# A change to a kernel

A Trainium2 kernel in raw Bass. Each change is traced through the code before it is run; then its result is given, and at the end why.

## The inputs

From the reference program:

~~~python
D_MODEL = 1024
BATCH = 1
SEQ = 256
DEPTH = 2
N_MIXERS = 2
N_HEADS = 8
HEAD_DIM = D_MODEL // N_HEADS
DIFF_HALF = HEAD_DIM // 2
MOBA_BLOCK = 256
MOBA_TOPK = 3
Q_BLOCK = 128
D_FF = -(-8 * D_MODEL // (3 * 256)) * 256
N_BUCKETS = 32
MAX_EXACT = N_BUCKETS // 2
MAX_DISTANCE = 2048
N_MOBA_LAYERS = (DEPTH + 1) // 2
N_DIFF_LAYERS = DEPTH // 2
RMS_EPS = 1e-6
NEG_INF = -1e30
DEPTH_2 = 1
D_MIX = D_MODEL
D_POOL = D_MIX // 2
D_LRU = D_MIX - D_POOL
POOL_WINDOWS = (2, 4, 8, 16)
N_POOL_GROUPS = len(POOL_WINDOWS)
POOL_GROUP_WIDTH = D_POOL // N_POOL_GROUPS
LRU_HEADS = 8
LRU_BLOCK = D_LRU // LRU_HEADS
CONV_WIDTH = 4
LRU_C = 8.0
D_FF_2 = 4 * D_MODEL
PLE_DIM = 256
D_IN_PROJ = D_POOL + D_LRU + D_LRU
_drawn_inputs = setup_inputs
def setup_inputs(seed=0):
    out = dict(first_inputs(seed))
    for name, value in second_inputs(seed + 1).items():
        if name != "x":
            out[name + "_2"] = value
    return out
def setup_inputs(seed=0):
    import zlib
    import numpy as np
    out = dict(_drawn_inputs(seed))
    spreads = {}
    factors = {'pool_b_2': 8.0,
     'pool_scale_2': 3.873,
     'conv_b_2': 8.0,
     'gate_a_b_2': 64.0,
     'gate_x_b_2': 64.0,
     'norm_ple_g_2': 36.693,
     'b_ple_gate_2': 200.0}
    for name, (base, spread) in spreads.items():
        noise = np.random.default_rng([zlib.crc32(name.encode()), seed]).standard_normal(out[name].shape)
        drawn = base * np.exp(spread * noise) if base else spread * noise
        out[name] = __import__('jax').numpy.asarray(drawn.astype(out[name].dtype))
    for name, factor in factors.items():
        out[name] = (out[name] * factor).astype(out[name].dtype)
    return out
~~~

## The kernel

This version passes the check below. Parts that the changes do not touch are left out, as marked.

~~~python
import math
from contextlib import ExitStack
import numpy as np
import concourse.bass as bass
from concourse import mybir
F32 = mybir.dt.float32
F32R = mybir.dt.float32r
BF16 = mybir.dt.bfloat16
ACT = mybir.ActivationFunctionType
ALU = mybir.AluOpType
AX_X = mybir.AxisListType.X
P = 128
D = 1024
KT = D // P
S = 256
ST = S // P
HALF_D = D // 2
DEPTH = 2
HEADS = 8
HD = D // HEADS
HALF = HD // 2
# ... lines 22 to 34 left out
LRU_BLOCK = 64
# ... lines 36 to 42 left out
FF_CHUNKS = D_FF // 256
# ... lines 44 to 54 left out
SH_A, SC_A, G_A, SH_F, SC_F, G_F = range(6)
# ... lines 56 to 58 left out
MISC = 3
FF_ACC = [4, 5, 6, 7]
OP_ACC = [[0, 1, 4, 7], [1, 2, 4, 7]]
FF_FIRST = [acc[0:2] for acc in OP_ACC]
# ... lines 63 to 65 left out
QK_TOKENS, QK_TURNED = [4, 5], [6, 7]
LRU_TOKENS, LRU_TURNED, RSTD_BANK = [2, 3], [4, 5], 6
UP_TOKENS, UP_TURNED = [0, 3], [1, 0]
# ... lines 69 to 79 stand in the diff
R_NORM, R_MIX, R_MLP, R_PLE, R_CONV_W, R_CONV_B, R_GA_B, R_GX_B, R_L, R_POOL_B, R_POOL_S = (
    0, 64, 72, 80, 88, 104, 108, 112, 116, 120, 124)
N_VECTORS = 11
N_LATE = 6
LRUC_STEPS = 17
FIRST_TWO = (SC_A, SH_A)
ADA = [(0, FIRST_TWO[m // 4], m % 4, (m + 1) % 3, m // 4) for m in range(8)]
ADA += [(0, G_A + c3, kp, c3, c3) for kp in range(4) for c3 in range(3)]
ADA += [(l, g, kp, j % 3, SLOT_COLS if l else SLOT_GF) for j, (l, g, kp) in enumerate(
    [(l, g, kp) for i, later in enumerate(FFN_MODS)
     for l, g, kp in [(1, later, kp) for kp in range(4)] + [(0, G_F, i)]] + [(0, G_F, 3)])]
ADA += [(1, g, kp, (kp + 1) % 2, slot) for g, slot in ((G_A, SLOT_GA), (SC_F, SLOT_COLS), (G_F, SLOT_GF)) for kp in range(4)]
# ... lines 92 to 98 stand in the diff
    return sum(ADA[i][3] == ADA[m][3] for i in range(FIRST_MODS, m + 1))
def ada_last(m):
    return max(i for i in range(m) if ADA[i][3] == ADA[m][3])
TWO_LOADS = [first + h for first in (FFN[0], ATTN[1], FFN[1]) for h in range(2)]
class Slab:
    def __init__(self, first):
        self.first = first
    def __add__(self, k):
        return Slab(self.first + k)
    @property
    def raw_place(self):
        return self.first % RAW
    @property
    def loads(self):
        return sum(2 if i in TWO_LOADS else 1 for i in range(self.raw_place, self.first + 1, RAW))
    @property
    def place(self):
        return self.first % RING
    @property
    def bank(self):
        return self.first % 3
    def plus(self, k):
        return self.first + k
# ... lines 122 to 137 left out
def build(nc, x, c, rel_bias, ada_w, ada_b, norm_g, moba_w_qkv, moba_w_o, diff_w_qkv, diff_w_o, diff_lambda,
# ... lines 139 to 141 left out
    V, A, T, G = nc.vector, nc.scalar, nc.tensor, nc.gpsimd
# ... lines 143 to 145 left out
    with ExitStack() as ctx:
# ... lines 147 to 156 left out
        yg = sb("yg", [P, ST, D])
        grow = sb("grow", [P, D])
        h_hi = sb("h_hi", [P, KT, S], F32R)
        h_lo = sb("h_lo", [P, KT, S], F32R)
# ... lines 161 to 167 left out
        bias = sb("bias", [P, HEADS, S])
# ... lines 169 to 172 left out
        ident = sb("ident", [P, P])
        ones = sb("ones", [P, P])
        ones_r = sb("ones_r", [P, P], F32R)
        zeros = sb("zeros", [P, 512], BF16)
        diag = sb("diag", [P, ST, P])
        c_act = sb("c_act", [P, KT])
        mods = sb("mods", [P, 12, KT])
        gain = sb("gain", [P, 4, KT])
# ... lines 181 to 209 left out
        def hidden_parts(chunk):
            at = slice(4 + 2 * (chunk - 1), 6 + 2 * (chunk - 1))
# ... lines 212 to 228 left out
        mult = gate_r
# ... lines 230 to 237 left out
        up = yg[:].rearrange("p a b -> p (a b)")[:, 0:CT * (PADW + S)].rearrange("p (t s) -> p t s", t=CT)
# ... lines 239 to 241 left out
        bias_row = yg[:, 0]
        ps = ctx.enter_context(nc.psum_tensor("ps", [P, 8, 512], F32))
        def half(c):
            return slice(c * HALF_D, (c + 1) * HALF_D)
        def tokens(t):
# ... lines 247 to 252 stand in the diff
        slab_hi, slab_lo, slab_done = sem("slab_hi"), sem("slab_lo"), sem("slab_done")
        front_hi, front_lo = sem("front_hi"), sem("front_lo")
        first_mods = [sem(f"first_mods_{i}") for i in range(FIRST_MODS)]
        ada_loaded = [sem(f"ada_loaded_{i}") for i in range(ADA_RING)]
        ada_acc, ada_reduced, mod_ready, gain_ready = (
            sem(n) for n in ("ada_acc", "ada_reduced", "mod_ready", "gain_ready"))
# ... lines 259 to 273 left out
        xs_ready, diag_ready, turned, t_ready, t_act_ready, hi_ready, h_ready = (
            sem(n) for n in ("xs_ready", "diag_ready", "turned", "t_ready", "t_act_ready", "hi_ready", "h_ready"))
# ... lines 276 to 282 left out
        pt_done, pt_ready, pv_done, o_hi_ready, o_ready = (
            sem(n) for n in ("pt_done", "pt_ready", "pv_done", "o_hi_ready", "o_ready"))
# ... lines 285 to 311 left out
        def wait_acc(engine, a, t, c, slab):
            if t == 1 and c == 1:
                engine.wait_ge(slab_done, slab + 1)
# ... lines 315 to 327 left out
        def on_all(v, at):
            return bass.AP(v.tensor, at, [[0, P], [1, D]])
        block = ctx.enter_context(nc.Block())
        @block.sync
        def _(sp):
            def load(n, src, parts):
# ... lines 334 to 343 stand in the diff
                for g in range(2):
                    src = w.rearrange("(h k p) n -> p h k n", p=P, k=4)[:, h, :, g * second:g * second + 256]
                    sp.dma_start(as_halves(raw[:, n.raw_place])[:, :, g * 256:(g + 1) * 256], src)                        .then_inc(slab_loaded[n.raw_place], 16)
            sp.dma_start(rowsA[0:ROW_C, :], ada_b.rearrange("l (t p) -> (l t) p", p=P)).then_inc(rowsA_loaded, 16)
            sp.dma_start(rowsA[ROW_C:ROW_C + KT, :], row_tiles(c[0])).then_inc(rowsA_loaded, 16)
            sp.dma_start(rowsA[ROW_SUBLN:ROWS_A, :], diff_subln_g).then_inc(rowsA_loaded, 16)
            sp.dma_start(rel_rows[:], rel_bias).then_inc(rel_loaded, 16)
            def first_mod(m):
                if m == 6:
                    sp.wait_ge(ada_acc, summed(1))
                sp.dma_start(first_mod_place(m), rows(ada_w[0][:, ds(ADA[m][1] * D, D)], ADA[m][2])).then_inc(first_mods[m], 16)
            first_mod(0)
            first_mod(1)
            sp.dma_start(xt[:], x[0].rearrange("(t p) d -> p t d", p=P)).then_inc(x_loaded, 16)
# ... lines 358 to 371 left out
            for r, n, src in vectors:
                sp.dma_start(rowsB[r:r + n, :], src).then_inc(rows_loaded, 16)
# ... lines 374 to 396 left out
            sp.wait_ge(diag_zero, 1)
            late = [(p_in, p_2[0, 0].rearrange("(t p) d -> p t d", p=P)),
                    (small_w[:, 2], pool_w_2[0].rearrange("g c d -> c g d"))]
            for g, w in enumerate((gate_a_w_2, gate_x_w_2)):
                for hh in range(2):
                    at = slice(hh * LRU_BLOCK, (hh + 1) * LRU_BLOCK)
                    late.append((small_w[at, g, :, at], w[0].rearrange("(t h) i j -> h i t j", h=2)[hh]))
            assert len(late) == N_LATE
            for dst, src in late:
                sp.dma_start(dst, src).then_inc(late_loaded, 16)
# ... lines 407 to 423 left out
            sp.wait_ge(mix_ready, 2)
            sp.dma_start(grow[:], on_all(norm_final_g_2, 0)).then_inc(final_row_loaded, 16)
            sp.dma_start(brow, on_all(b_ple_gate_2, 0)).then_inc(brow_loaded, 16)
# ... lines 427 to 431 left out
            for n, (t, hc) in enumerate(BY_TILE):
                sp.wait_ge(out_ready, n + 1)
                sp.dma_start(out[0, t * P:(t + 1) * P, half(hc)], out_tok[:, t, half(hc)]).then_inc(stored, 16)
            sp.wait_ge(stored, 16 * 4)
        @block.gpsimd
        def _(pool):
            def load_ada(m):
# ... lines 439 to 441 left out
                pool.wait_ge(ada_acc, summed(max(ada_last(m) + 1, min(m - 2, FIRST_MODS))))
                pool.dma_start(ada_place(place), rows(ada_w[l][:, ds(g * D, D)], kp)).then_inc(ada_loaded[place], 16)
            def load_gate_rows(b):
                l, k, g = b // 2, 1 + 2 * (b % 2), (G_A, G_F)[b % 2]
                pool.wait_ge(h_ready, 4 * (b + 1))
                pool.wait_ge(ada_acc, summed(ADA_GA if b else ADA_LATER))
# ... lines 448 to 451 left out
            G.memset(ident[:], 0.0).then_inc(ident_step, 1)
# ... lines 453 to 465 left out
            pool.wait_ge(ada_acc, summed(FIRST_MODS))
            pool.dma_start(bias[:], bass.AP(line_dram.tensor, 0, [[1, P], [LINE, HEADS], [1, S]])).then_inc(bias_loaded, 16)
# ... lines 468 to 470 left out
            for m in range(FIRST_MODS, len(ADA)):
                if m == FIRST_MODS + 2:
                    pool.wait_ge(h_ready, 4)
                elif m == ADA_LATER + 2:
                    pool.wait_ge(h_ready, 8)
# ... lines 476 to 482 left out
        def _(pe):
            def three(out_ap, hi_s, lo_s, hi_m, lo_m, start, stop):
                T.matmul(out_ap, hi_s, hi_m, start=start, stop=False, skip_group_check=True)
                T.matmul(out_ap, hi_s, lo_m, start=False, stop=False, skip_group_check=True)
                return T.matmul(out_ap, lo_s, hi_m, start=False, stop=stop, skip_group_check=True)
            def col_slab(n, bank=None, meanwhile=None, z=None):
# ... lines 489 to 511 stand in the diff
                        cs = slice(o * P, o * P + P)
                        last = three(ps[:, bank, o * S:(o + 1) * S], wh[:, k, cs], wl[:, k, cs],
                                     h_hi[:, k], h_lo[:, k], k == 0 and o == 0, k == KT - 1)
                    if meanwhile and k == 2:
                        meanwhile()
                last.then_inc(slab_done, 1)
# ... lines 518 to 551 stand in the diff
                for k in range(KT):
                    if k == KT // 2:
                        pe.wait_ge(slab_lo, n.plus(1))
                    for t in range(ST):
                        last = three(ps[:, n.bank, t * 256:(t + 1) * 256], h_hi[:, k, tokens(t)],
                                     h_lo[:, k, tokens(t)], wh[:, k], wl[:, k], k == 0 and t == 0, k == KT - 1)
                    if meanwhile and k in meanwhile:
                        meanwhile[k]()
                last.then_inc(slab_done, 1)
            def row_part(n, banks, parts, t, c, first, stop):
                hi, lo = parts
                wh, wl = as_rows(w_hi[:, n.place]), as_rows(w_lo[:, n.place])
                for k in range(2):
                    if (t, c) == (0, 0):
                        pe.wait_ge((front_lo, slab_lo)[k], n.plus(1))
                    last = three(ps[:, banks[2 * t + c]], hi[:, k, tokens(t)], lo[:, k, tokens(t)],
# ... lines 568 to 582 stand in the diff
                        last = row_part(n, banks, parts, t, c, False, False)
                        if t == 1 and c == 1:
                            last.then_inc(slab_done, 1)
                        if meanwhile and (t, 0, c) == at:
                            meanwhile()
# ... lines 588 to 595 left out
                last.then_inc(slab_done, 1)
            def reduce_mods(bank, slots):
                for s, slot in enumerate(slots):
                    for t in range(KT):
                        last = T.matmul(ps[:, bank, s * KT + t:s * KT + t + 1], ada_sum[:, slot, t * P:(t + 1) * P],
                                        ones[:, 0:1], start=True, stop=True)
                last.then_inc(ada_reduced, 1)
            def spread_row(banks, b):
                pe.wait_ge(gate_lo_ready, 2 * b + 2)
                for c in range(2):
                    hi, lo = gate_split(b, c)
# ... lines 607 to 620 stand in the diff
                    fs = slice((4 * c + f) * P, (4 * c + f + 1) * P)
                    last = T.transpose(ps[:, TURN[z][2 * t + c], f * P:(f + 1) * P], xt[:, t, fs], ident[:])
                last.then_inc(turned, 1)
# ... lines 624 to 630 stand in the diff
            def turn_raw(z, t):
                for c in range(2):
                    pe.wait_ge(x_ready, 4 * (z - 1) + 2 * t + c + 1)
# ... lines 634 to 643 left out
            T.transpose(ps[:, 0, 0:ROWS_A], rowsA[0:ROWS_A, :], ident[0:ROWS_A, 0:ROWS_A]).then_inc(tab_turned, 1)
# ... lines 645 to 651 left out
            def direct(bank, m, ks, first):
                pe.wait_ge(first_mods[m], 16)
                for k in ks:
# ... lines 655 to 661 stand in the diff
                for t in range(KT):
# ... lines 663 to 670 stand in the diff
            for t, c in BY_HALF:
# ... lines 672 to 681 stand in the diff
                units = 1 + l
                def turn_probs(pairs, banks):
                    pe.wait_ge(p_ready, pairs)
                    for hh in range(2):
                        u, b = hh * units, banks[hh]
                        T.transpose(ps[:, b, 0:P], prob[:, u, S:S + P], ident[:])
                        T.transpose(ps[:, b, P:2 * P], prob[:, u, 0:P], ident[:])
                        last = T.transpose(ps[:, b, 2 * P:3 * P], prob[:, u, P:2 * P], ident[:])
                    last.then_inc(pt_done, 1)
                def attend(pairs):
                    pe.wait_ge(qkv_out, pairs * 3)
                    v = qkv[:, 2]
                    pe.wait_ge(pt_ready, pairs)
                    if l:
                        pe.wait_ge(o_ready, pairs - 1)
                    for hh in range(2):
                        hs = slice(hh * HD, hh * HD + HD)
                        if l == 0:
                            T.matmul(ps[:, MISC, hh * S:(hh + 1) * S], v[:, 0, hs], pt[:, hh, 0:S],
                                     start=True, stop=False, skip_group_check=True)
                            last = T.matmul(ps[:, MISC, hh * S + P:(hh + 1) * S], v[:, 1, hs], pt[:, hh, S:S + P],
                                            start=False, stop=True, skip_group_check=True)
                        else:
                            early, late = (ps[:, MISC, hh * S + t * P:hh * S + (t + 1) * P] for t in range(ST))
                            T.matmul(early, pt[:, hh, 0:P], v[:, 0, hs], start=True, stop=True, skip_group_check=True)
                            T.matmul(late, pt[:, hh, P:2 * P], v[:, 0, hs], start=True, stop=False,
                                     skip_group_check=True)
                            last = T.matmul(late, pt[:, hh, 2 * P:3 * P], v[:, 1, hs], start=False, stop=True,
                                            skip_group_check=True)
                    last.then_inc(pv_done, 1)
# ... lines 712 to 755 left out
                n = Slab(OPROJ[l])
                def heads(j):
                    return o_hi[:, 2 * j:2 * j + 2], o_lo[:, 2 * j:2 * j + 2]
# ... lines 759 to 770 stand in the diff
                    reduce_mods(2, (1, 2))
                else:
                    reduce_mods(0, (SLOT_COLS,))
                    turn_heads(PAIRS)
# ... lines 775 to 780 stand in the diff
                    last = T.matmul(to, ada_lo[:, ts], ones_r[:, 0:2], start=False, stop=True, skip_group_check=True)
                    if t == KT - 1:
                        last.then_inc(ada_reduced, 1)
                def down(n, chunks, parts, meanwhile=None):
                    pe.wait_ge(hid_lo_ready, chunks)
                    row_slab(n, FF_ACC, hidden_parts(parts), chunks == base + 1, meanwhile)
# ... lines 787 to 790 left out
                base = FF_CHUNKS * l
# ... lines 792 to 795 left out
                pe.wait_ge(hid_ready, base + 1)
# ... lines 797 to 803 left out
                for chunk in range(2, FF_CHUNKS - 1):
                    n = Slab(FFN[l] + 3 * chunk - 1)
                    gate_up(n, base + chunk)
                    if chunk == FF_CHUNKS - 2:
                        pe.wait_ge(mod_ready, 7)
                        spread_row((FF_FREE[l], MISC), 2 * l + 1)
                    turns = l == 0 and chunk in TURN_CHUNKS
                    if turns:
# ... lines 812 to 818 stand in the diff
                pe.wait_ge(hid_lo_ready, base + chunk)
                row_last_two(n + 2, FF_ACC, hidden_parts((chunk - 1) % 2), hidden_parts(chunk % 2),
                             lambda: pe.wait_ge(hid_lo_ready, base + chunk + 1),
# ... lines 822 to 883 left out
            for t, c in BY_TILE:
                last = row_part(n, PROJ_BANKS, (o_hi[:, 0:2], o_lo[:, 0:2]), t, c, True, True)
                last.then_inc(slab_done if (t, c) == (1, 1) else acc_done, 1)
            turn_raw(6, 0)
            turn_raw(6, 1)
            def gate_part(n, j, t):
                wh, wl = as_halves(w_hi[:, n.place]), as_halves(w_lo[:, n.place])
                for k in range(4):
                    if t == 0 and k % 2 == 0:
                        pe.wait_ge((front_lo, slab_lo)[k // 2], n.plus(1))
# ... lines 894 to 899 left out
            pe.wait_ge(h_ready, 4 * 6 + 1)
            gate_part(n, 0, 0)
            pe.wait_ge(h_ready, 4 * 6 + 3)
            gate_part(n, 0, 1).then_inc(slab_done, 1)
            pe.wait_ge(h_ready, 4 * 6 + 4)
            gate_part(n + 1, 1, 0).then_inc(gate_done, 1)
            gate_part(n + 1, 1, 1).then_inc(slab_done, 1)
# ... lines 907 to 909 left out
            gate_part(n + 2, 2, 1).then_inc(slab_done, 1)
            gate_part(n + 3, 3, 1).then_inc(slab_done, 1)
        @block.scalar
        def _(act):
            def split_hi(n):
# ... lines 915 to 917 left out
                if n.first >= RING:
                    act.wait_ge(slab_done, n.plus(1 - RING))
                A.activation(w_hi[:, n.place, FRONT], raw[:, n.raw_place, FRONT], ACT.Copy).then_inc(front_hi, 1)
                A.activation(w_hi[:, n.place, BACK], raw[:, n.raw_place, BACK], ACT.Copy).then_inc(slab_hi, 1)
            def y_square(b, a, banks, slab, t, c):
                wait_acc(act, a, t, c, slab)
                if 4 * b + 2 * t + c > 1:
                    act.wait_ge(ysq_done, 4 * b + 2 * t + c - 1)
                A.activation(junk[c], ps[:, banks[2 * t + c]], ACT.Square, accum_out=ssy[:, b, t, c:c + 1])\
                    .then_inc(ysq_done, 1)
            def y_root(b, t):
                act.wait_ge(y_var, 2 * b + t + 1)
                act.wait_ge(ysq_done, 4 * b + 2 * t + 2)
                A.activation(rmsy[:, b, t:t + 1], ssy[:, b, t, 1:2], ACT.Sqrt, bias=vary[:, b, t:t + 1],
                             scale=1.0 / D).then_inc(y_rms, 1)
            def x_square(z, t, c):
# ... lines 934 to 939 left out
                else:
                    left, of = h_part(h_lo, t, c), xt[:, t, half(c)].rearrange("p (f s) -> p f s", f=4)
                A.activation(left, of, ACT.Square, accum_out=ssx[:, z, t, c:c + 1]).then_inc(xsq_done, 1)
            def x_root(z, t):
                act.wait_ge(x_var, 2 * z + t + 1)
                act.wait_ge(xsq_done, 4 * z + 2 * t + 2)
# ... lines 946 to 960 stand in the diff
            def gate_hi(b):
                act.wait_ge(ada_acc, summed(GATE_PART[b] + 1))
                if b == 1:
                    act.wait_ge(ada_reduced, 7)
                elif b == 3:
                    act.wait_ge(slab_done, OPROJ[1] + KT // 2)
                for c in range(2):
                    A.activation(gate_split(b, c)[0], ada_sum[:, ADA[GATE_PART[b]][4], half(c)], ACT.Copy)\
                        .then_inc(gate_hi_ready, 1)
            def y_squares(b, a, banks, slab, t):
                for c in range(2):
                    y_square(b, a, banks, slab, t, c)
                y_root(b, t)
# ... lines 974 to 977 left out
            def post_norm(b, a, banks, slab, gains, gains_done, shift):
                z = b + 1
# ... lines 980 to 994 stand in the diff
                else:
                    act.wait_ge(slab_done, n.plus(2))
                A.activation(junk[t], ps[:, banks[t]], ACT.Copy).then_inc(tok_ready, 1)
            act.wait_ge(tab_ready, 1)
            A.activation(c_act[:], tabA[:, ROW_C:ROW_C + KT], ACT.Silu).then_inc(c_ready, 1)
            act.wait_ge(const_ready, 3)
            A.activation(ones_r[:], ones[:], ACT.Copy)
# ... lines 1002 to 1018 left out
            for l in range(DEPTH):
                units = 1 + l
                def exps(pairs):
                    act.wait_ge(s_negmax, pairs)
                    for u in range(2 * units):
                        A.activation(prob[:, u, 0:S], prob[:, u, 0:S], ACT.Exp, bias=maxes[:, 0, u:u + 1],
                                     accum_out=sums[:, 0, u:u + 1])
                        last = A.activation(prob[:, u, S:S + P], prob[:, u, S:S + P], ACT.Exp,
                                            bias=maxes[:, 1, u:u + 1], accum_out=sums[:, 1, u:u + 1])
                    last.then_inc(s_exp, 1)
                def copy_turned(pairs, banks):
                    act.wait_ge(pt_done, pairs)
                    both = slice(banks[0], banks[1] + 1, banks[1] - banks[0])
                    A.activation(pt[:].rearrange("p h (b s) -> p h b s", b=3),
                                 ps[:, both, 0:LINE].rearrange("p h (b s) -> p h b s", b=3)[:, :, :, ::-1], ACT.Copy)\
                        .then_inc(pt_ready, 1)
                def heads_out(pairs, j, at):
                    act.wait_ge(pv_done, pairs)
                    if l == 0:
                        A.activation(o_hi[:, at], ps[:, MISC], ACT.Copy).then_inc(o_hi_ready, 1)
# ... lines 1039 to 1046 left out
                def heads_hi(j, at):
                    act.wait_ge(head_turned, j)
                    A.activation(o_hi[:, at], ps[:, MISC], ACT.Copy, scale=subln[:, 0:1]).then_inc(o_hi_ready, 1)
                def queries_out(banked):
                    A.activation(qkv[:, 0].rearrange("p h (t s) -> p (h t) s", t=ST),
                                 banked.rearrange("p (u s) -> p u s", u=2 * ST)[:, :, ::-1], ACT.Copy,
                                 scale=(HALF if l else HD) ** -0.5).then_inc(qkv_out, 1)
                def values_out(n):
                    act.wait_ge(slab_done, n.plus(1))
                    A.activation(qkv[:, 2], ps[:, n.bank], ACT.Copy).then_inc(qkv_out, 1)
# ... lines 1057 to 1124 left out
                base = FF_CHUNKS * l
# ... lines 1126 to 1188 left out
            for t in range(CT):
                A.activation(xb[:, t], ul[:, t, 0:S], ACT.Identity, bias=tabB[:, R_CONV_B + t:R_CONV_B + t + 1],
                             scale=tabB[:, R_CONV_W + t:R_CONV_W + t + 1]).then_inc(conv_first, 1)
# ... lines 1192 to 1213 left out
            for t in range(CT):
                last = A.activation(pool_d[:, t], ps[:, 4 + t // 2, (t % 2) * S:(t % 2) * S + S], ACT.Identity,
                                    bias=pool_bs[:, t:t + 1], scale=tabB[:, R_POOL_S + t:R_POOL_S + t + 1])
# ... lines 1217 to 1299 left out
            for t in range(ST):
                act.wait_ge(xsq_done, 4 * 7 + 3 + t)
                A.activation(rmsx[:, 7, t:t + 1], ssx[:, 7, t, 1:2], ACT.Sqrt, bias=varx[:, 7, t:t + 1],
                             scale=1.0 / D).then_inc(x_rms, 1)
        @block.vector
        def _(dve):
# ... lines 1306 to 1311 left out
            def back(n):
                if n.first >= N_SLABS:
                    return
                dve.wait_ge(slab_hi, n.plus(1))
                V.tensor_tensor(w_lo[:, n.place, BACK], raw[:, n.raw_place, BACK],
                                w_hi[:, n.place, BACK].bitcast(F32), ALU.subtract).then_inc(slab_lo, 1)
# ... lines 1318 to 1320 left out
            def ada(m):
                _, _, kp, place, slot = ADA[m]
                if m < FIRST_MODS:
                    buffer = first_mod_place(m)
                    dve.wait_ge(first_mods[m], 16)
                else:
                    buffer = ada_place(place)
                    dve.wait_ge(ada_loaded[place], 16 * ada_turn(m))
                for k in range(2):
                    if (m, k) in BY_TENSOR:
                        continue
                    scalar = c_act[:, 2 * kp + k:2 * kp + k + 1]
                    if kp == 0 and k == 0:
                        V.tensor_scalar(ada_sum[:, slot], buffer[:, k], scalar, None, ALU.mult).then_inc(ada_acc, 1)
                    else:
                        dve.wait_ge(ada_acc, summed(m, k))
                        V.scalar_tensor_tensor(out=ada_sum[:, slot], in0=buffer[:, k], scalar=scalar,
                                               in1=ada_sum[:, slot], op0=ALU.mult, op1=ALU.add)\
                            .then_inc(ada_acc, 1)
# ... lines 1340 to 1345 left out
            def mod(g, sums):
                V.tensor_tensor(mods[:, g], sums, tabA[:, g * KT:(g + 1) * KT], ALU.add).then_inc(mod_ready, 1)
            def gain_of(i, mods_done):
# ... lines 1349 to 1351 left out
                V.scalar_tensor_tensor(out=gain[:, i], in0=mods[:, g], scalar=1.0, in1=tabB[:, row:row + KT],
                                       op0=ALU.add, op1=ALU.mult).then_inc(gain_ready, 1)
# ... lines 1354 to 1374 left out
            def x_update(b, t):
                dve.wait_ge(y_rstd, 2 * b + t + 1)
                dve.wait_ge(y_gained, 4 * b + 2 * t + 2)
                for c in range(2):
                    V.scalar_tensor_tensor(out=xt[:, t, half(c)], in0=yg[:, t, half(c)], scalar=rsy[:, b, t:t + 1],
                                           in1=xt[:, t, half(c)], op0=ALU.mult, op1=ALU.add).then_inc(x_ready, 1)
            def x_inverse(z, t):
                dve.wait_ge(xsq_done, 4 * z + 2 * t + 1)
                V.tensor_scalar(varx[:, z, t:t + 1], ssx[:, z, t, 0:1], 1.0 / D, EPS, ALU.mult, ALU.add)\
# ... lines 1384 to 1387 left out
                for c in range(2):
                    V.tensor_scalar(yg[:, t, half(c)], xt[:, t, half(c)], rsx[:, z, t:t + 1], None, ALU.mult)\
# ... lines 1390 to 1399 stand in the diff
                g = tabB[:, row + 4 * c:row + 4 * c + 4].rearrange("p (f o) -> p f o", o=1).to_broadcast([P, 4, P])
                V.tensor_tensor(turned_tile(t, c), ps[:, TURN[z][2 * t + c]].rearrange("p (f s) -> p f s", f=4), g,
                                ALU.mult).then_inc(t_ready, 1)
            def lo_part(z, unit, t, c):
                dve.wait_ge(hi_ready, 4 * z + unit + 1)
                V.tensor_tensor(h_part(h_lo, t, c), turned_tile(t, c), h_part(h_hi, t, c).bitcast(F32),
# ... lines 1406 to 1413 stand in the diff
                y_gain(b, banks, 0, 0)
                y_gain(b, banks, 0, 1)
                y_inverse(b, 0)
                x_update(b, 0)
                x_inverse(z, 0)
                y_variance(b, 1)
# ... lines 1420 to 1432 stand in the diff
                return ps[:, n.bank].rearrange("p (o s) -> p o s", o=2)
            V.memset(ones[:], 1.0).then_inc(const_ready, 1)
            V.memset(zeros[:], 0.0).then_inc(const_ready, 1)
# ... lines 1436 to 1441 left out
            for m in range(4):
                ada(m)
            dve.wait_ge(ident_step, 2)
# ... lines 1445 to 1450 stand in the diff
            dve.wait_ge(tab_turned, 2)
            V.tensor_copy(tabB[:], ps[:, 2, 0:P]).then_inc(tab_ready, 1)
            ada(7)
            dve.wait_ge(tab_ready, 2)
            gain_of(0, 1)
            front(Slab(0))
            dve.wait_ge(ada_reduced, 2)
            mod(SH_A, ps[:, 1, 0:KT])
# ... lines 1459 to 1468 stand in the diff
            def lambda_sum():
                dve.wait_ge(lam_exp, 1)
                V.tensor_tensor(lam_s[:, 0:1], lam_s[:, 3:4], lam_s[:, 2:3], ALU.subtract).then_inc(lam_step, 1)
                dve.wait_ge(lam_step, 3)
                V.tensor_scalar(neg_lam[:], lam_s[:, 0:1], -LAMBDA_INIT, None, ALU.add).then_inc(lam_step, 1)
# ... lines 1474 to 1495 left out
            for l in range(DEPTH):
# ... lines 1497 to 1631 left out
                base = FF_CHUNKS * l
# ... lines 1633 to 1938 left out
~~~

## The check

Each version is built for the chip and then run in the instruction-level simulator with its race detector on. The run must end, and the outputs must be finite and agree with the reference within bounds. A version can fail by a data race, a semaphore race, a deadlock, NaN or inf, wrong values, a read of memory that it has not written, or a refusal by the build. The simulator fills memory that was never written with NaN and refuses most reads of bytes that still belong to an earlier tile.

## Change 1, to the kernel above

~~~diff
--- before.py
+++ after.py
@@ -69,11 +69,9 @@
 PROJ_BANKS = [0, 1, 2, 3]
 GATE_BANKS = [0, 1, 2, 3]
 TURN = [[4, 5, 6, 7], [2, 3, 5, 6], [0, 1, 2, 3], [0, 3, 5, 6], [0, 1, 4, 5], [1, 2, 4, 5], [4, 5, 6, 7]]
-WARM = {1: 1, 2: 4, 3: 2}
 BY_TILE = [(0, 0), (0, 1), (1, 0), (1, 1)]
 BY_HALF = [(0, 0), (1, 0), (0, 1), (1, 1)]
-Z_NEED = {0: (2, 4)}
-T_BASE = [0, 2, 4, 6, 8, 12, 16]
+T_BASE = [0, 2, 6, 10, 14, 18, 22]
 ROW_C = 6 * DEPTH * KT
 ROW_SUBLN = ROW_C + KT
 ROWS_A = ROW_SUBLN + 1
@@ -92,7 +90,7 @@
 FIRST_MODS = 8
 TURN_CHUNKS = (3, 5, 8)
 ADA_LATER, ADA_GA, ADA_SCF, ADA_GF = 20, 36, 40, 44
-BY_TENSOR = ((5, 0), (5, 1), (7, 1))
+BY_TENSOR = ((5, 1), (7, 1))
 def summed(m, k=0):
     return 2 * m + k - sum(block < (m, k) for block in BY_TENSOR)
 def ada_turn(m):
@@ -247,6 +245,9 @@
             return slice(t * P, (t + 1) * P)
         def turned_tile(t, c):
             return yg[:, t, half(c)].rearrange("p (f s) -> p f s", f=4)
+        def turned_to(z, t, f):
+            bank, at = (TURN[z][f // 2], f % 2) if 0 < z < 4 else (TURN[z][2 * t + f // 4], f % 4)
+            return ps[:, bank, at * P:(at + 1) * P]
         def h_part(h, t, c):
             return h[:, 4 * c:4 * c + 4, tokens(t)]
         slab_loaded = [sem(f"slab_loaded_{i}") for i in range(RAW)]
@@ -334,10 +335,9 @@
                 if n.first >= RAW:
                     sp.wait_ge(slab_lo, n.plus(1 - RAW))
                 else:
+                    sp.wait_ge(ada_acc, summed(n.first + 4))
                     if n.first + 3 == BY_TENSOR[0][0]:
                         sp.wait_ge(direct_done, 1)
-                    else:
-                        sp.wait_ge(ada_acc, summed(n.first + 4))
                 sp.dma_start(parts(raw[:, n.raw_place]), src).then_inc(slab_loaded[n.raw_place], 16)
             def load_two(n, w, h, second):
                 sp.wait_ge(slab_lo, n.plus(1 - RAW))
@@ -489,23 +489,26 @@
                 pe.wait_ge(front_lo, n.plus(1))
                 wh, wl = as_cols(w_hi[:, n.place]), as_cols(w_lo[:, n.place])
                 bank = n.bank if bank is None else bank
-                first = 0
                 if z is not None:
-                    first = 4
-                    pe.wait_ge(hi_ready, 4 * z + Z_NEED[z][0])
-                    for o in range(2):
-                        to, cs = ps[:, bank, o * S:(o + 1) * S], slice(o * P, o * P + P)
-                        for k in range(4):
-                            T.matmul(to, wh[:, k, cs], h_hi[:, k], start=k == 0 and o == 0, stop=False,
-                                     skip_group_check=True)
-                            T.matmul(to, wl[:, k, cs], h_hi[:, k], start=False, stop=False, skip_group_check=True)
-                    pe.wait_ge(h_ready, 4 * z + Z_NEED[z][0])
-                    for o in range(2):
-                        to, cs = ps[:, bank, o * S:(o + 1) * S], slice(o * P, o * P + P)
-                        for k in range(4):
-                            T.matmul(to, wh[:, k, cs], h_lo[:, k], start=False, stop=False, skip_group_check=True)
-                    pe.wait_ge(h_ready, 4 * z + Z_NEED[z][1])
-                for k in range(first, KT):
+                    for c in range(2):
+                        pe.wait_ge(hi_ready, 4 * z + 2 * c + 2)
+                        if c:
+                            pe.wait_ge(slab_lo, n.plus(1))
+                        for o in range(2):
+                            to, cs = ps[:, bank, o * S:(o + 1) * S], slice(o * P, o * P + P)
+                            for k in range(4 * c, 4 * c + 4):
+                                T.matmul(to, wh[:, k, cs], h_hi[:, k], start=k == 0 and o == 0, stop=False,
+                                         skip_group_check=True)
+                                T.matmul(to, wl[:, k, cs], h_hi[:, k], start=False, stop=False, skip_group_check=True)
+                        pe.wait_ge(h_ready, 4 * z + 2 * c + 2)
+                        for o in range(2):
+                            to, cs = ps[:, bank, o * S:(o + 1) * S], slice(o * P, o * P + P)
+                            for k in range(4 * c, 4 * c + 4):
+                                last = T.matmul(to, wh[:, k, cs], h_lo[:, k], start=False, stop=k == KT - 1,
+                                                skip_group_check=True)
+                    last.then_inc(slab_done, 1)
+                    return
+                for k in range(KT):
                     if k == KT // 2:
                         pe.wait_ge(slab_lo, n.plus(1))
                     for o in range(2):
@@ -518,34 +521,27 @@
             def first_two(n, z, banks, turn_second):
                 for t in range(ST):
                     for s in range(2):
-                        if t == 0:
-                            pe.wait_ge(front_lo, n.plus(s + 1))
                         wh, wl = as_halves(w_hi[:, (n + s).place]), as_halves(w_lo[:, (n + s).place])
-                        if s == 0:
-                            pe.wait_ge(hi_ready, 4 * z + 2 * t + 1)
-                            for k in range(4):
-                                if (t, k) == (0, 2):
-                                    pe.wait_ge(slab_lo, n.plus(1))
-                                T.matmul(ps[:, banks[t]], h_hi[:, k, tokens(t)], wh[:, k], start=k == 0, stop=False,
-                                         skip_group_check=True)
-                                T.matmul(ps[:, banks[t]], h_hi[:, k, tokens(t)], wl[:, k], start=False, stop=False,
-                                         skip_group_check=True)
-                            pe.wait_ge(h_ready, 4 * z + 2 * t + 1)
-                            for k in range(4):
-                                last = T.matmul(ps[:, banks[t]], h_lo[:, k, tokens(t)], wh[:, k], start=False, stop=False,
-                                                skip_group_check=True)
-                        else:
-                            pe.wait_ge(h_ready, 4 * z + 2 * t + 2)
-                            for k in range(4):
-                                if (t, k) == (0, 2):
-                                    turn_second()
-                                    pe.wait_ge(slab_lo, n.plus(2))
-                                last = three(ps[:, banks[t]], h_hi[:, 4 + k, tokens(t)], h_lo[:, 4 + k, tokens(t)],
-                                             wh[:, k], wl[:, k], False, k == 3)
+                        pe.wait_ge(hi_ready, 4 * z + 2 * t + s + 1)
+                        for k in range(4):
+                            if t == 0 and k % 2 == 0:
+                                pe.wait_ge((front_lo, slab_lo)[k // 2], n.plus(s + 1))
+                            T.matmul(ps[:, banks[t]], h_hi[:, 4 * s + k, tokens(t)], wh[:, k], start=s == 0 and k == 0,
+                                     stop=False, skip_group_check=True)
+                            T.matmul(ps[:, banks[t]], h_hi[:, 4 * s + k, tokens(t)], wl[:, k], start=False, stop=False,
+                                     skip_group_check=True)
+                        if (t, s) == (0, 1) and z > 3:
+                            turn_second()
+                        pe.wait_ge(h_ready, 4 * z + 2 * t + s + 1)
+                        for k in range(4):
+                            last = T.matmul(ps[:, banks[t]], h_lo[:, 4 * s + k, tokens(t)], wh[:, k], start=False,
+                                            stop=s == 1 and k == 3, skip_group_check=True)
                         if t == 1:
                             last.then_inc(slab_done, 1)
                     if t == 0:
                         last.then_inc(first_done, 1)
+                        if z <= 3:
+                            turn_second()
             def v_slab(n, meanwhile=None):
                 pe.wait_ge(front_lo, n.plus(1))
                 wh, wl = as_cols(w_hi[:, n.place]), as_cols(w_lo[:, n.place])
@@ -568,15 +564,12 @@
                                  wh[:, k, half(c)], wl[:, k, half(c)], first and k == 0, stop and k == 1)
                 return last
             def row_slab(n, banks, parts, first, meanwhile=None):
-                for t, c in BY_TILE:
+                for quarter, (t, c) in enumerate(BY_TILE):
                     last = row_part(n, banks, parts, t, c, first, False)
-                    if meanwhile and (t, c) != (1, 1):
-                        meanwhile(2 * (2 * t + c))
-                        meanwhile(2 * (2 * t + c) + 1)
-                last.then_inc(slab_done, 1)
-                if meanwhile:
-                    meanwhile(6)
-                    meanwhile(7)
+                    if quarter == 3:
+                        last.then_inc(slab_done, 1)
+                    if meanwhile:
+                        meanwhile(quarter)
             def row_last_two(n, banks, parts, parts_next, wait_next, meanwhile=None, at=None):
                 for t in range(ST):
                     for c in range(2):
@@ -607,14 +600,13 @@
                     T.matmul(ps[:, banks[c]], ones_r[:], hi, start=True, stop=False, skip_group_check=True)
                     last = T.matmul(ps[:, banks[c]], ones_r[:], lo, start=False, stop=True, skip_group_check=True)
                 last.then_inc(ada_reduced, 1)
-            def keep_warm(bank, n):
+            def keep_warm(n):
                 for _ in range(n):
-                    T.matmul(ps[:, bank], zeros[:, 0:P], zeros[:], start=True, stop=True, skip_group_check=True)
+                    T.matmul(ps[:, MISC], zeros[:, 0:P], zeros[:], start=True, stop=True, skip_group_check=True)
             def turn_scaled(z, t, c):
                 pe.wait_ge(xs_ready, 4 * z + 2 * t + c + 1)
-                for f in range(4):
-                    fs = slice((4 * c + f) * P, (4 * c + f + 1) * P)
-                    last = T.transpose(ps[:, TURN[z][2 * t + c], f * P:(f + 1) * P], yg[:, t, fs], ident[:])
+                for f in range(4 * c, 4 * c + 4):
+                    last = T.transpose(turned_to(z, t, f), yg[:, t, f * P:(f + 1) * P], ident[:])
                 last.then_inc(turned, 1)
             def turn_plain(z, t, c):
                 for f in range(4):
@@ -624,7 +616,6 @@
             def turn_first(z):
                 for c in range(2):
                     turn_scaled(z, 0, c)
-                keep_warm(WARM[z], 8)
             def turn_second(z):
                 for c in range(2):
                     turn_scaled(z, 1, c)
@@ -655,7 +646,7 @@
                     at = 2 * ADA[m][2] + k
                     for t in range(KT):
                         last = T.matmul(ps[:, bank, t:t + 1], first_mod_place(m)[:, k, t * P:(t + 1) * P],
-                                        c_act[:, at:at + 1], start=first and k == 0 and t == 0, stop=False,
+                                        c_act[:, at:at + 1], start=first and t == 0, stop=False,
                                         skip_group_check=True)
                 last.then_inc(direct_done, 1)
             def direct_end(bank, slot):
@@ -663,8 +654,8 @@
                     last = T.matmul(ps[:, bank, t:t + 1], ada_sum[:, slot, t * P:(t + 1) * P], ones[:, 0:1],
                                     start=False, stop=t == KT - 1, skip_group_check=True)
                 last.then_inc(ada_reduced, 1)
-            pe.wait_ge(ada_acc, summed(3))
-            keep_warm(MISC, 8)
+            pe.wait_ge(ada_acc, summed(2))
+            keep_warm(26)
             pe.wait_ge(ada_acc, summed(4))
             reduce_mods(0, (0,))
             pe.wait_ge(xs_ready, 4)
@@ -672,10 +663,12 @@
                 turn_scaled(0, t, c)
             pe.wait_ge(rows_loaded, 16 * N_VECTORS)
             T.transpose(ps[:, 2, 0:P], rowsB, ident[:]).then_inc(tab_turned, 1)
-            direct(1, 5, range(2), True)
+            direct(1, 5, (1,), True)
+            keep_warm(10)
             direct(1, 7, (1,), False)
             pe.wait_ge(ada_acc, summed(8))
             direct_end(1, 1)
+            keep_warm(10)
             pe.wait_ge(mod_ready, 2)
             pe.wait_ge(tab_ready, 2)
             for l in range(DEPTH):
@@ -759,12 +752,15 @@
                 pe.wait_ge(s_biased, pairs)
                 pe.wait_ge(o_ready, PAIRS * l + 1)
                 row_slab(n, OP_ACC[l], heads(0), True)
-                turn_probs(pairs, (5, 6))
-                pe.wait_ge(pt_ready, pairs)
-                spread_row((5, 6), 2 * l)
-                attend(pairs)
+                def last_attention(quarter):
+                    if quarter == 1:
+                        turn_probs(pairs, (5, 6))
+                    elif quarter == 2:
+                        pe.wait_ge(pt_ready, pairs)
+                        spread_row((5, 6), 2 * l)
+                        attend(pairs)
                 pe.wait_ge(o_ready, PAIRS * l + 2)
-                row_slab(n + 1, OP_ACC[l], heads(1), False)
+                row_slab(n + 1, OP_ACC[l], heads(1), False, last_attention)
                 if l:
                     pe.wait_ge(ada_acc, summed(ADA_GF))
                 if l == 0:
@@ -775,6 +771,9 @@
                 pe.wait_ge(o_ready, PAIRS * l + 3)
                 row_last_two(n + 2, OP_ACC[l], heads(2), heads(3), lambda: pe.wait_ge(o_ready, PAIRS * l + 4))
                 turn_first(2 * l + 1)
+                def reduce_two(quarter):
+                    reduce_tile(2 * quarter)
+                    reduce_tile(2 * quarter + 1)
                 def reduce_tile(t):
                     ts, to = slice(t * P, (t + 1) * P), ps[:, MISC, 2 * t:2 * t + 2]
                     T.matmul(to, ada_hi[:, ts], ones_r[:, 0:2], start=True, stop=False, skip_group_check=True)
@@ -812,7 +811,7 @@
                         i = TURN_CHUNKS.index(chunk)
                         pe.wait_ge(ada_lo_ready, i + 1)
                         pe.wait_ge(mod_ready, i + 4)
-                    down(n + 2, base + chunk, (chunk - 1) % 2, reduce_tile if turns else None)
+                    down(n + 2, base + chunk, (chunk - 1) % 2, reduce_two if turns else None)
                 chunk = FF_CHUNKS - 1
                 n = Slab(FFN[l] + 3 * chunk - 1)
                 gate_up(n, base + chunk)
@@ -946,15 +945,21 @@
                 A.activation(rmsx[:, z, t:t + 1], ssx[:, z, t, 1:2], ACT.Sqrt, bias=varx[:, z, t:t + 1],
                              scale=1.0 / D).then_inc(x_rms, 1)
             def hi_part(z, unit, t, c):
-                act.wait_ge(t_ready, T_BASE[z] + (unit if z > 3 else unit // 2) + 1)
+                act.wait_ge(t_ready, T_BASE[z] + (unit if z else unit // 2) + 1)
                 A.activation(h_part(h_hi, t, c), turned_tile(t, c), ACT.Copy).then_inc(hi_ready, 1)
             def t_modulated(z, unit, t, c, gains, shift):
                 act.wait_ge(turned, 4 * z + unit + 1)
-                for f in range(4):
+                for f in range(2 if z else 0, 4):
                     k = 4 * c + f
-                    last = A.activation(turned_tile(t, c)[:, f], ps[:, TURN[z][2 * t + c], f * P:(f + 1) * P],
-                                        ACT.Identity, bias=mods[:, shift, k:k + 1], scale=gains[:, k:k + 1])
+                    last = A.activation(turned_tile(t, c)[:, f], turned_to(z, t, k), ACT.Identity,
+                                        bias=mods[:, shift, k:k + 1], scale=gains[:, k:k + 1])
                 last.then_inc(t_act_ready, 1)
+            def modulated(z, t, c, gains, shift):
+                unit = 2 * t + c
+                t_modulated(z, unit, t, c, gains, shift)
+                act.wait_ge(t_act_ready, 4 * z - 2 + unit + 1)
+                act.wait_ge(t_ready, T_BASE[z] + unit + 1)
+                A.activation(h_part(h_hi, t, c), turned_tile(t, c), ACT.Copy).then_inc(hi_ready, 1)
             def own_hi_part(count, t, c):
                 act.wait_ge(t_act_ready, count)
                 A.activation(h_part(h_hi, t, c), turned_tile(t, c), ACT.Copy).then_inc(hi_ready, 1)
@@ -980,15 +985,15 @@
                 A.preload_act_table(ACT.Sqrt)
                 y_squares(b, a, banks, slab, 0)
                 x_squares(z, 0)
-                y_squares(b, a, banks, slab, 1)
+                y_square(b, a, banks, slab, 1, 0)
+                y_square(b, a, banks, slab, 1, 1)
                 act.wait_ge(gain_ready, gains_done)
-                t_modulated(z, 1, 0, 1, gains, shift)
-                hi_part(z, 0, 0, 0)
-                own_hi_part(2 * z + 1, 0, 1)
+                modulated(z, 0, 0, gains, shift)
+                y_root(b, 1)
+                modulated(z, 0, 1, gains, shift)
                 x_squares(z, 1)
-                t_modulated(z, 3, 1, 1, gains, shift)
-                hi_part(z, 2, 1, 0)
-                own_hi_part(2 * z + 2, 1, 1)
+                modulated(z, 1, 0, gains, shift)
+                modulated(z, 1, 1, gains, shift)
             def tokens_out(n, banks, t):
                 if t == 0:
                     act.wait_ge(first_done, 2)
@@ -1390,10 +1395,10 @@
                         .then_inc(xs_ready, 1)
             def t_modulated(z, unit, t, c, gains, shift):
                 dve.wait_ge(turned, 4 * z + unit + 1)
-                for f in range(4):
+                for f in range(2 if z else 4):
                     k = 4 * c + f
-                    last = V.tensor_scalar(turned_tile(t, c)[:, f], ps[:, TURN[z][2 * t + c], f * P:(f + 1) * P],
-                                           gains[:, k:k + 1], mods[:, shift, k:k + 1], ALU.mult, ALU.add)
+                    last = V.tensor_scalar(turned_tile(t, c)[:, f], turned_to(z, t, k), gains[:, k:k + 1],
+                                           mods[:, shift, k:k + 1], ALU.mult, ALU.add)
                 last.then_inc(t_ready, 1)
             def t_plain(z, unit, t, c, row):
                 dve.wait_ge(turned, 4 * z + unit + 1)
@@ -1406,8 +1411,8 @@
                                 ALU.subtract).then_inc(h_ready, 1)
             def post_norm(b, banks, gains, gains_done, shift):
                 z = b + 1
-                def turned_part(t):
-                    t_modulated(z, 2 * t, t, 0, gains, shift)
+                def turned_part(unit):
+                    t_modulated(z, unit, *BY_TILE[unit], gains, shift)
                 def low_part(unit):
                     lo_part(z, unit, *BY_TILE[unit])
                 y_variance(b, 0)
@@ -1420,13 +1425,15 @@
                 y_gain(b, banks, 1, 0)
                 dve.wait_ge(gain_ready, gains_done)
                 turned_part(0)
+                turned_part(1)
                 y_gain(b, banks, 1, 1)
+                low_part(0)
                 y_inverse(b, 1)
-                low_part(0)
                 x_update(b, 1)
                 low_part(1)
                 x_inverse(z, 1)
-                turned_part(1)
+                turned_part(2)
+                turned_part(3)
                 low_part(2)
                 low_part(3)
             def bank(n):
@@ -1445,6 +1452,7 @@
             for t in range(ST):
                 x_inverse(0, t)
             ada(4)
+            ada(5)
             dve.wait_ge(ada_reduced, 1)
             mod(SC_A, ps[:, 0, 0:KT])
             ada(6)
@@ -1459,10 +1467,10 @@
             dve.wait_ge(gain_ready, 1)
             dve.wait_ge(mod_ready, 2)
             t_modulated(0, 0, 0, 0, gain[:, 0], SH_A)
-            back(Slab(0))
+            t_modulated(0, 2, 0, 1, gain[:, 0], SH_A)
             lo_part(0, 0, 0, 0)
             lo_part(0, 1, 1, 0)
-            t_modulated(0, 2, 0, 1, gain[:, 0], SH_A)
+            back(Slab(0))
             lo_part(0, 2, 0, 1)
             lo_part(0, 3, 1, 1)
             split_lo(Slab(1))
~~~

### Trace

1. The diff in order.
   - Constants: `WARM` and `Z_NEED` go, and `T_BASE` becomes `[0, 2, 6, 10, 14, 18, 22]`.
   - `BY_TENSOR` loses (5, 0). `turned_to` places the transposes for z 1..3.
   - `load` waits on `ada_acc` for every early slab and keeps `direct_done` for one.
   - `col_slab` gets a separate z path; `first_two` is reordered.
   - `row_slab` calls `meanwhile` once a quarter. `keep_warm` writes only bank 3. `direct` gets a new start flag.
   - The last attention pair moves into `row_slab(n + 1)`; `reduce_two` wraps `reduce_tile`.
   - ACT and DVE each modulate half of every unit for z 1..3, and both `post_norm` orders change. DVE gains `ada(5)` and moves `back(Slab(0))`.

2. `T_BASE` and `t_ready`. For z = 0, DVE calls `t_modulated(0, 0, ...)` and `t_modulated(0, 2, ...)`: two increments, so z = 1 starts at 2. For z = 1, 2, 3, DVE runs `turned_part(0..3)`: four each, giving 6, 10, 14. The old table had steps of 4 from z = 4, and the new one keeps 14, 18, 22. `hi_part` takes `unit if z else unit // 2`; for z = 0, units 0 and 1 need 1 and units 2 and 3 need 2. On ACT, z = 0 leaves `t_act_ready` at 2, the count that the unchanged base formula expects. `4 * z - 2 + unit + 1` gives 3..6, 7..10 and 11..14. The counts agree.

3. `BY_TENSOR = ((5, 1), (7, 1))`. `ada(5)` has kp 1, slot 1. Its k = 0 waits `summed(5, 0)` = 10, reached by five mods of two. It raises the count to 11 = `summed(6)`; `ada(6)` gives 13 = `summed(7)`; `ada(7)` adds one for 14 = `summed(8)`. PE adds blocks (5, 1) and (7, 1) with `direct(1, 5, (1,), True)` and `direct(1, 7, (1,), False)`, so no block is lost or doubled. With ks = (1,) the old start condition `k == 0` would never hold. The new `first and t == 0` clears bank 1's bits once; the Trainium skill's PSUM page says later matmuls without `first_mm` overwrite where the bit is clear, so columns 1..7 start clean.

4. Slab 2's load overwrites the raw buffer tied to mod 5, now read by both DVE and PE. It waits `summed(6)` = 11, which follows DVE's read, and `direct_done` 1, which follows PE's. `direct` still increments once per call. Does the added wait close a cycle? `ada(5)` needs `first_mods[5]` and `ada(4)`, and the direct matmuls already needed that load. No cycle shows.

5. `keep_warm(26)` now starts at `summed(2)` = 4. The `zeros` memset precedes every `ada` on the DVE queue, and ACT's `const_ready` wait is separate. Mods 0 and 1 are complete at 4, behind the memset. The two `keep_warm(10)` calls write bank 3 between groups in banks 1 and 2, and `TURN[0]` is 4..7, so no open group shares a bank with them. Any earlier reader of bank 3 in lines 645 to 651 is not visible.

6. `col_slab` with z. `Z_NEED` had only key 0, so z is 0 and units run by half: units 0, 1 are c = 0 for both t. `hi_ready` 2 then 4 and `h_ready` 2 then 4 match k 0..3 then 4..7. `slab_lo` is awaited before k = 4, as in the general loop. DVE now does `lo_part` 0 and 1 before `back(Slab(0))`; these need only ACT's `hi_ready`, and PE needs `slab_lo` only at c = 1. The old z path began its loop at k = 4, so it never reached `meanwhile` at k == 2; returning early loses nothing.

7. `turned_to` for 0 < z < 4 ignores t: for z = 1, f 0..7 occupy banks 2, 2, 3, 3, 5, 5, 6, 6 for both token tiles. Can `turn_second` overwrite t = 0 columns still being read? It waits `xs_ready` for `x_inverse(z, 1)`. That waits `xsq_done`, incremented by ACT's `x_squares(z, 1)`, which stands after `modulated(z, 0, 1, ...)`. That call waits for `t_act_ready` of unit 1 (all ACT reads of t = 0) and for `t_ready` of unit 1 (all DVE reads of t = 0). Both readers have therefore completed through semaphores before the second transposes start.

8. Bank conflicts during modulation. DVE reads f 0, 1 of a half from `TURN[z][2c]`; ACT reads f 2, 3 from `TURN[z][2c + 1]`. PE fills c = 1's two other banks meanwhile. For z = 1, y banks are 0, 1, 4, 7 and turn banks 2, 3, 5, 6; z = 2 has 4..7 against 0..3; z = 3 has 1, 2, 4, 7 against 0, 3, 5, 6. All are disjoint.

9. t = 0 now uses all four banks, two of them earlier than before. Banks 5 and 6 (z = 1, 3) held the spread gate row. A VectorE instruction may take only one PSUM tensor input, by the PSUM page of the Trainium skill, so `y_gain` cannot read that row beside its accumulator in PSUM; `grow` fits as an SBUF row made from it. Both halves are needed for t = 0's `y_gain`, hence before `xs_ready`. For z = 2, bank 3's reduced mods were covered by `mod_ready`, and its row by the same chain. The lines that make it are left out, but no unsafe reader appears.

10. `yg` holds y, then xs, then the modulated tile. Each half is rewritten only after `turned` for its unit. DVE writes f 0, 1 and ACT f 2, 3, and ACT's Copy waits for both counts. `lo_part` waits `hi_ready`, so it follows both. No race.

11. `post_norm` deadlock. DVE does units 0 and 1, `y_gain(1, 1)`, then `low_part(0)`, needing ACT's first `modulated`; that precedes `y_root(b, 1)`. `y_root` needs `y_variance(b, 1)`, already issued. `y_inverse` and `x_update` follow; `low_part(1)` needs ACT's second `modulated`, whose `t_ready` already exists. Then `x_squares(z, 1)` and `x_inverse(z, 1)` handshake. The queues advance.

12. `first_two`. For z ≤ 3 PE finishes t = 0 using `h_ready` 4z + 2, produced before `x_inverse(z, 1)`, then turns t = 1. Its weight waits cover k = 0 and k = 2 for both s; start is at (s, k) = (0, 0), stop at (1, 3); `slab_done` rises twice and `first_done` once. For z > 3 the turn comes before `h_ready`, and `turn_raw`'s own wait is on `x_ready`. Writes of t = 1 to banks 2, 3, 5, 6 are consumed before `h_ready` 4z + 4, so later users are held.

13. `row_slab`: `reduce_two` covers tiles 0..7 in quarters 0..3, as before. `last_attention` runs the transposes after quarter 1 and the rest after quarter 2; banks 5, 6 and 3 avoid both `OP_ACC` lists. The moved waits matter: `o_ready` `PAIRS * l + 2` and the weights of slab n + 1 now precede the last `turn_probs`. For l = 1, the `attend` before the last already waits `o_ready` 6, so pair 2's output was issued earlier. For l = 0, pair 3 reuses `MISC`, so pair 2's reads are earlier too. If ACT's `split_hi` of that slab stood after `copy_turned` of the last pair, PE and ACT would block each other. Those ACT and DVE lines (1057 to 1124, 1497 to 1631) are left out, so this stays open.

14. No fault follows from the printed lines. The riskiest new access is the shared t = 0 / t = 1 transposition area, closed by the chain from `x_squares(z, 1)` through `xsq_done` and `xs_ready` to `turn_second`. The residual doubt is the split order in step 13. The forecast is a pass.

Verdict before the run: it passes the check (chance of passing: 75 in 100).

### Result

The version passed the check. It also gave the right result on a Trainium2 chip.

## Why change 1 passed

A near version deadlocked:

~~~text
DeadlockException: Deadlock detected!
simulate(): machine quiescent with 43 timeline(s) still parked — deadlock:
  core 0 I-435: parked on SemWait { wait: SyncWait { sync_type: semaphore, id: 119, ant_name: Some("ada_acc"), wait_mode: sem_ge_imm, wait_value: Some(14), wait_reg: None }, receive_overhead_ns: 8 }
  core 0 I-655: parked on SemWait { wait: SyncWait { sync_type: semaphore, id: 119, ant_name: Some("ada_acc"), wait_mode: sem_ge_imm, wait_value: Some(14), wait_reg: None }, receive_overhead_ns: 29 }
[cut]
~~~

From that version to this one:

~~~diff
--- before.py
+++ after.py
@@ -1453,4 +1453,5 @@
                 x_inverse(0, t)
             ada(4)
+            ada(5)
             dve.wait_ge(ada_reduced, 1)
             mod(SC_A, ps[:, 0, 0:KT])
~~~

The change drops (5, 0) from `BY_TENSOR`, so that block of the modulation sum moves from PE to DVE, while `direct(1, 5, (1,), True)` leaves PE only block (5, 1). Every later target of `summed` then counts one more `ada_acc` increment. The added `ada(5)` supplies it.

Five mods give 10. `ada(5)` waits for 10 and makes 11 = `summed(6)`. `ada(6)` makes 13 = `summed(7)`. `ada(7)` makes 14 = `summed(8)`.

The near version differs only by `ada(5)`. Its count reaches 10, then `ada(6)` asks for 11 with nothing on any engine left to supply it. DVE likely parks there, and the slab load waiting `summed(n.first + 4)` = 11 likely parks too. The message shows two waits for 14. They are likely `pe.wait_ge(ada_acc, summed(8))` and `pool.wait_ge(ada_acc, summed(FIRST_MODS))`, two printed waits with that value; the message names no engine.

The rule comes from the code: a change to the exclusion table needs a producer for each increment it restores. The load also needs both of its waits, on `ada_acc` and `direct_done`, because DVE and PE now both read mod 5's buffer.

The trace in hindsight. The forecast was right, and step 3 decided it: its 10, 11, 13 and 14 recount correctly, and step 4 covers the two readers of mod 5.

Two statements are false. Step 2 calls the base formula for `t_act_ready` unchanged, but the diff replaces `2 * z + 1` and `2 * z + 2` with `4 * z - 2 + unit + 1`; both start z = 1 from 2, so its counts stand. Step 5 says the warm-up calls write bank 3 "between groups in banks 1 and 2". The first `keep_warm(10)` runs inside bank 1's open group, started by `direct(1, 5, (1,), True)` and stopped in `direct_end`. Bank 3 is still a different bank, so its closing stands.

Steps 5, 9 and 13 left doubts on unprinted lines: bank 3's earlier readers, the making of `grow`, and the order of `split_hi` against the last attention pair. The passing run settles these for the simulator; the separate chip run gave the right result. Step 14 ranked the shared transposition area above the count that the near version broke.

To carry over. When a table of excluded blocks feeds a semaphore-count formula and an entry is removed, check that the engine now owing that block issues its increment before the first wait that counts it, and that the other engine stops computing it.
